# A change to a kernel

A Trainium2 kernel in raw Bass. Each change is traced through the code before it is run; then its result is given, and at the end why.

## The inputs

From the reference program:

~~~python
D_MODEL = 1024
BATCH = 1
SEQ = 256
DEPTH = 2
HEAD_DIM = 64
BRANCH_WIDTH = D_MODEL
N_BRANCH = 3
SSM_INNER = BRANCH_WIDTH
SSM_HEAD_DIM = 64
SSM_HEADS = SSM_INNER // SSM_HEAD_DIM
SSM_GROUPS = 4
SSM_HEADS_PER_GROUP = SSM_HEADS // SSM_GROUPS
SSM_STATE = 128
SSM_CONV_DIM = SSM_INNER + 2 * SSM_GROUPS * SSM_STATE
CONV_WIDTH = 4
SSD_CHUNK = 128
SWA_HEADS = BRANCH_WIDTH // HEAD_DIM
SWA_KV_HEADS = 4
SWA_GROUP = SWA_HEADS // SWA_KV_HEADS
SWA_WINDOW = 128
SWA_BLOCK = 128
FOX_HEADS = BRANCH_WIDTH // HEAD_DIM
FOX_BLOCK = 128
ROPE_THETA = 10000.0
NORM_EPS = 1e-6
IN_SIZES = (SSM_CONV_DIM, SSM_INNER, SSM_HEADS,
            SWA_HEADS * HEAD_DIM, SWA_KV_HEADS * HEAD_DIM, SWA_KV_HEADS * HEAD_DIM, BRANCH_WIDTH,
            FOX_HEADS * HEAD_DIM, FOX_HEADS * HEAD_DIM, FOX_HEADS * HEAD_DIM, FOX_HEADS, BRANCH_WIDTH,
            N_BRANCH * D_MODEL)
N_IN = sum(IN_SIZES)
DEPTH_2 = 1
MEM_LEN = 256
SSM_WIDTH = 512
SSM_GROUP = 16
SSM_STATE_2 = 64
def setup_inputs(seed=0):
    out = dict(first_inputs(seed))
    for name, value in second_inputs(seed + 1).items():
        if name != "x":
            out[name + "_2"] = value
    return out
def setup_inputs(seed=0):
    import zlib
    import numpy as np
    out = dict(_drawn_inputs(seed))
    spreads = {}
    factors = {'sinks': 3.731,
     'g_mem_2': 8.0,
     'lam_re_2': 64.0,
     'log_dt_2': 173.504,
     'c_im_2': 28.816,
     'g_q_2': 26.126,
     'g_k_2': 35.378,
     'g_qm_2': 6.594,
     'g_km_2': 7.961,
     'b_group_2': 52.976,
     'b_expert_2': 36.951,
     'lam_im_2': 8.0,
     'b_re_2': 8.0,
     'b_im_2': 8.0,
     'c_re_2': 8.0,
     'w_glu_2': 4.385,
     'g_ffn_2': 6.909}
    for name, (base, spread) in spreads.items():
        noise = np.random.default_rng([zlib.crc32(name.encode()), seed]).standard_normal(out[name].shape)
        drawn = base * np.exp(spread * noise) if base else spread * noise
        out[name] = __import__('jax').numpy.asarray(drawn.astype(out[name].dtype))
    for name, factor in factors.items():
        out[name] = (out[name] * factor).astype(out[name].dtype)
    return out
~~~

## The kernel

This version passes the check below. Parts that the changes do not touch are left out, as marked.

~~~python
from contextlib import ExitStack
from dataclasses import dataclass
import numpy as np
import concourse.bass as bass
from concourse import mybir
F32 = mybir.dt.float32
F32R = mybir.dt.float32r
BF16 = mybir.dt.bfloat16
I32 = mybir.dt.int32
ALU = mybir.AluOpType
ACT = mybir.ActivationFunctionType
AX = mybir.AxisListType.X
ADD, SUB, MUL, MAX, MIN = ALU.add, ALU.subtract, ALU.mult, ALU.max, ALU.min
P = 128
D = 1024
S = 256
T = S // P
KD = D // P
# ... lines 19 to 23 left out
LAYERS = 2
AHEAD = 3
PK = 2
CH = 512
# ... lines 28 to 33 stand in the diff
KVH = 4
# ... lines 35 to 41 left out
EXP, FF = 32, 512
NGRP, EPG = 4, 8
MORE = 3
# ... lines 45 to 48 left out
RING, LOOK = 8, 6
# ... lines 50 to 57 left out
UNITS = [(t, h) for t in range(T) for q in range(0, HEADS, 4) for h in (q, q + 1)]
# ... lines 59 to 69 left out
    for _ in main:
        pass
def run(steps):
    for _ in steps:
        pass
def idle(n):
    for _ in range(n):
# ... lines 77 to 82 left out
    def __call__(self, sem, by=1):
# ... lines 84 to 87 left out
        self.engine, self.sem, self.n = engine, sem, {}
        self.last = None
    def did(self, inst, sem=None, value=None):
        sem = self.sem if sem is None else sem
        if value is None:
            value = self.n.get(sem.name, 0) + 1
        self.n[sem.name] = value
        inst.then_inc(sem, 1)
        self.last = (sem, value)
    def prev(self):
        sem, value = self.last
        self.engine.wait_ge(sem, value)
class Banks:
    def __init__(self, slots):
        self.slots, self.at = slots, 0
# ... lines 103 to 117 left out
class Chunk:
    name: tuple
    lhs: tuple
    src: object
    n_k: int
    n: int
    out: str
    dst: object = None
    scale: object = None
    bias: object = None
    first: bool = False
# ... lines 129 to 134 stand in the diff
        starts = {}
        def sb(name, cols, dt=F32):
            starts[name] = -(-nc.sbuf_base // 32) * 32
            return ctx.enter_context(nc.sbuf_tensor(name, [P, cols], dt))
        def over_tile(name, cols, tile, skip=0, dt=F32R):
            return nc.alloc_sbuf_tensor_at(name, [P, cols], dt, offset=starts[tile] + 4 * skip)
        def sem(name):
            return ctx.enter_context(nc.semaphore(name))
        own_act, own_dve, own_pool = sem("act"), sem("dve"), sem("pool")
        in_consts, in_x, in_rows, in_mem, in_pos = (sem("in_" + n) for n in ("consts", "x", "rows", "mem", "pos"))
# ... lines 145 to 163 stand in the diff
        m_hi, m_lo, m_used = sem("m_hi_made"), sem("m_lo_made"), sem("m_used")
# ... lines 165 to 171 stand in the diff
        y_hi, y_lo = sb("y_hi", KD * S, F32R), sb("y_lo", KD * S, F32R)
        merged = sb("merged", T * D)
        R = [sb(f"r{i}", T * D) for i in range(11)]
# ... lines 175 to 181 stand in the diff
        maskbf = sb("masks_bf16", 3 * P, BF16)
# ... lines 183 to 186 left out
        ident, upto, ones_gt = consts[:, 0:128], consts[:, 128:256], consts[:, 256:512]
        ones, above = consts[:, 256:384], consts[:, 384:512]
        causal01 = consts[:, 128:256]
        causal_mask, window_mask = maskbf[:, 0:P], maskbf[:, P:3 * P]
        def tok(ap):
            return ap.rearrange("p (t c) -> p t c", t=T)
# ... lines 193 to 196 left out
        hT = tuple(by_k(a[:, :], KD) for a in (h_hi, h_lo))
        yT = tuple(by_k(a[:, :], KD) for a in (y_hi, y_lo))
        h_all, y_all = (by_k(over_tile(n + "_all", KD * S, n + "_hi", 0, F32)[:, :], KD) for n in ("h", "y"))
        at = [0]
# ... lines 201 to 211 stand in the diff
        es_b = stat(T * HEADS)
# ... lines 213 to 227 left out
        COLS1, COLS2 = d["cols_at"][0:2], d["cols_at"][2]
        ROWS1, ROWS2 = d["rows_at"][0:2], d["rows_at"][2]
        scaled_splits = [0]
        def split(tag, src, pair, n_k, ready=None, heads=None, col0=None, whole=False):
            scaled_splits[0] += col0 is not None and not whole
            return Split(tag, src, pair, n_k, ready, heads, col0, scaled_splits[0], whole)
        def cols_of(tag, w, c0, n, dst3, dcol, kind="plain", scale=None, lhs=hT, whole=False):
            got = []
            for o in range(0, n, CH):
                m = min(CH, n - o)
                got.append(Chunk((tag, o // CH), lhs, w[:, c0 + o:c0 + o + m], KD, m, kind,
                                 dst=lambda t, o=o, m=m: dst3[:, t, dcol + o:dcol + o + m], scale=scale, whole=whole))
            return got
        def mix_of(tag, y3, n_k, wg, wp, bias, first, lhs=None, **ready):
# ... lines 242 to 257 left out
        xbc = [tok(R[0][:, :]), tok(R[1][:, :])]
        za, kvb, qb, zb = tok(R[2][:, :]), tok(R[7][:, 0:D]), tok(R[6][:, :]), tok(R[8][:, :])
        cq, ck, cv, zc = (tok(R[i][:, :]) for i in range(4))
        y_a, y_b, y_c = (tok(R[i][:, :]) for i in (5, 8, 3))
# ... lines 262 to 272 left out
        q_rot = tok(R[9][:, :])
# ... lines 274 to 291 stand in the diff
                              gb[:, g0 + i * D:g0 + (i + 1) * D], i == 0, **ready)
# ... lines 293 to 310 left out
        def mix2(i, tag, y, wup, first=False, **ready):
            return mix_of((tag, 2), y, 4, w2[:, GATES2 + i * D:GATES2 + (i + 1) * D], d[wup], None, first, **ready)
        e2["memory"] = mix2(1, "dsa", y_dsa, "w_up_dsa", True, heads="dsa")
        e2["ssm"] = mix2(2, "mem", y_m, "w_up_mem", heads="mem")
# ... lines 315 to 333 stand in the diff
            return 8 if x == 0 else UNITS_OF if x < BLOCKS else 4
        def unit_halves(u):
            tiles = w_halves + [(y_hi, y_lo), (y_hi, y_lo), (h_hi, h_lo), (h_hi, h_lo)]
            hi, lo = tiles[u % RING]
# ... lines 338 to 345 left out
        ht = [tok(over_tile(f"ht_{n}", T * D, f"r{2 + i}")[:, :]) for i, n in enumerate(("hi", "lo"))]
        xt = [tuple(by_k(over_tile(f"xt_{n}{i}", KD * 2 * P, f"r{4 + 2 * i + j}")[:, :], KD) for j, n in enumerate(("hi", "lo"))) for i in range(2)]
# ... lines 348 to 356 left out
        both = bias_rows[0][:, 0:144].rearrange("p (q e) -> p q e", q=2 * T)
# ... lines 358 to 363 left out
        row_i = bias_rows[1][:, 4:4 + 2 * PAIRS].bitcast(I32)
# ... lines 365 to 375 stand in the diff
        @block.tensor
        def tensor_program(e):
            nx = Awaited()
            bulk, work, mixed, ssm_banks = Banks([0, 1, 2, 3]), Banks([4, 5, 6]), Banks([7]), Banks([4, 5, 6, 7])
            n_piece, n_used, n_bias = [0], [0], [0]
            def take(ring, key):
                b = ring.turn()
                uses[b] += 1
                if uses[b] > 1:
                    e.wait_ge(drained[b], uses[b] - 1)
                acc[key] = (b, uses[b])
                return b, banks[b]
            def await_drained(key):
                b, n = acc[key]
                e.wait_ge(drained[b], n)
# ... lines 391 to 409 left out
            def product(out_, stat_pair, mov_pair, first, last, shared=False):
                (sh, sl), (mh, ml) = stat_pair, mov_pair
                e.matmul(out_, sh, mh, start=first, stop=False, skip_group_check=shared)
                e.matmul(out_, sh, ml, start=False, stop=False, skip_group_check=shared)
                return e.matmul(out_, sl, mh, start=False, stop=last, skip_group_check=shared)
            def next_piece():
                n = n_piece[0]
                n_piece[0] += 1
                e.wait_ge(w_lo, n + 1)
                return (n,) + halves(n)
# ... lines 420 to 428 left out
            def dense(chunks):
                for c in chunks:
                    if c.split is not None:
# ... lines 432 to 446 stand in the diff
                            for k in range(PK):
# ... lines 448 to 460 left out
            def attention(tag, units, heads, dv, hs, keys_of, scores, v_of, p_buf, pT_buf):
                per_bank = min(CH // dv, heads)
                filled = {}
                for i in range(len(units) + 2):
# ... lines 465 to 480 left out
                    if i >= 2:
# ... lines 482 to 485 left out
                        for j in range(2):
# ... lines 487 to 498 left out
                            if filled[g] == per_bank:
                                done.then_inc(full[b], 1)
                    yield
            def mamba(l):
# ... lines 503 to 508 stand in the diff
                transposes(("b_tok", l), [bcT[:, g, 0:P] for g in range(GROUPS)])
                yield
                yield
                e.wait_ge(adt_ready, l + 1)
# ... lines 513 to 553 left out
            def window(l):
# ... lines 555 to 561 left out
                def scores(h, t, dst):
                    keys, par = (t + 1) * P, HD * (h % 2)
# ... lines 564 to 568 left out
                yield
# ... lines 570 to 593 stand in the diff
            def prepare():
                yield
                e.wait_ge(normed_made, nx(normed_made, T))
# ... lines 597 to 793 left out
        def vector_program(v):
# ... lines 795 to 797 left out
            def await_full(key):
                b, n = acc[key]
                v.wait_ge(full[b], n)
                return b, n, banks[b]
            def await_drained(key):
                b, n = acc[key]
                v.wait_ge(drained[b], n)
            def tt(out_, a, b, op, sem=None, value=None):
                o.did(v.tensor_tensor(out_, a, b, op), sem, value)
            def ts(out_, a, s1, s2, op0, op1=None, sem=None, value=None):
                o.did(v.tensor_scalar(out_, a, s1, s2, op0) if op1 is None else v.tensor_scalar(out_, a, s1, s2, op0, op1), sem, value)
            def stt(out_, a, s1, b, op0, op1, sem=None, value=None):
                o.did(v.scalar_tensor_tensor(out_, a, s1, b, op0, op1), sem, value)
# ... lines 811 to 833 left out
            def do_split(s):
# ... lines 835 to 847 left out
                for g in range(len(groups) + 1):
                    if g < len(groups):
                        k = groups[g][2]
                        b, n, bank = await_full(("split", s.tag, g))
                        if g >= 2:
                            v.wait_ge(split_made, 4 * s.order - 5 + g)
                        tt(by_k(scratch[2 + g % 2][:, 0:w * P], w), by_k(bank[:, 0:w * P], w), bc(small_cols[:, s.col0 + k:s.col0 + k + w], P), MUL, drained[b], n)
                    if g:
                        hi, lo = groups[g - 1][1]
# ... lines 857 to 863 stand in the diff
                        v.wait_ge(tanh_made, nx(tanh_made))
# ... lines 865 to 883 left out
            n_piece, n_fed = [0], [0]
# ... lines 885 to 890 left out
            def dense(chunks):
# ... lines 892 to 901 stand in the diff
                stt(r, x, -1.0, x, MUL, MAX, abs_made)
                v.wait_ge(exp_abs, nx(exp_abs))
# ... lines 904 to 920 left out
            def mamba(l):
                col = COLS1[l]
                for half in range(2):
# ... lines 924 to 939 left out
                    v.wait_ge(tanh_made, nx(tanh_made))
                    ts(R[3 + half][:, :], R[3 + half][:, :], 0.5, 0.5, MUL, ADD)
                    o.prev()
                    tt(R[half][:, :], R[half][:, :], R[3 + half][:, :], MUL, conv_ready)
# ... lines 944 to 950 stand in the diff
                stt(dt, dtr, 0.0, dt, MAX, ADD)
                o.prev()
                v.wait_ge(a_made, l + 1)
# ... lines 954 to 1020 left out
            def attention(tag, units, heads, dv, hs, keys_of, before, y3, stats_of, sink=None, gated=False):
                mx_all, sum_all = stats_of
                per_bank = min(CH // dv, heads)
                filled = {}
                for i in range(len(units) + 2):
                    if i < len(units):
                        t, h0 = units[i]
                        before(i, t, h0)
                        b, n, bank = await_full(("sc", tag, i))
                        c = t * heads + h0
                        mx = mx_all[:, c:c + hs + 1:hs]
                        o.did(v.tensor_reduce(mx, bank[:, 0:2 * keys_of(t)].rearrange("p (h k) -> p h k", h=2), AX, MAX))
                        o.prev()
                        if sink is not None:
                            tt(mx, mx, sink[:, h0:h0 + hs + 1:hs], MAX)
                            o.prev()
                        ts(mx, mx, -1.0, None, MUL, sem=max_made)
                    if i >= 2:
                        t, h0 = units[i - 2]
                        for j in range(2):
                            g = (t, (h0 + j * hs) // per_bank)
                            filled[g] = filled.get(g, 0) + 1
                            if filled[g] == per_bank:
                                first = g[1] * per_bank
                                finish(tag, g, t, first, i - 2, heads, dv, per_bank, y3, mx_all, sum_all, sink, gated)
                    yield
# ... lines 1047 to 1070 left out
            def window(l):
                await_drained(((("kv", l), 0), 1))
                for t in range(T):
# ... lines 1074 to 1076 left out
                    rope(k_dup[:, t, :, 0, :], kvb[:, t, 0:256].rearrange("p (g c) -> p g c", g=KVH), cosT[:, t, :], sinT[:, t, :],
# ... lines 1078 to 1107 stand in the diff
                o.prev()
# ... lines 1109 to 1461 left out
            def moe():
# ... lines 1463 to 1506 left out
                for t in range(T):
# ... lines 1508 to 1510 left out
                    o.prev()
# ... lines 1512 to 1522 stand in the diff
                weave(dense(L[l]["forget"]), forget(l), n_pieces(L[l]["forget"]), FORGET)
# ... lines 1524 to 1546 left out
        def scalar_program(a):
# ... lines 1548 to 1552 left out
            def await_full(key):
                b, n = acc[key]
                a.wait_ge(full[b], n)
                return b, banks[b]
            def await_drained(key):
                b, n = acc[key]
                a.wait_ge(drained[b], n)
# ... lines 1560 to 1580 left out
            def do_split(s):
# ... lines 1582 to 1587 left out
                for g, (hi, lo), k in groups_of(s):
                    if s.col0 is None:
                        b, bank = await_full(("split", s.tag, g))
                        a.copy(hi, by_k(bank[:, 0:w * P], w)).then_inc(half_made, 1)
                    else:
# ... lines 1593 to 1598 stand in the diff
                        if c.scale is None:
                            a.copy(c.dst(t), bank[:, 0:c.n]).then_inc(drained[b], 1)
                        else:
                            a.mul(c.dst(t), bank[:, 0:c.n], c.scale).then_inc(drained[b], 1)
# ... lines 1603 to 1626 left out
            def dense(chunks):
# ... lines 1628 to 1637 stand in the diff
                b, bank = await_full(key)
                a.copy(dst, bank).then_inc(drained[b], 1)
            def copy_blocks(key, yT_, n_k):
                w = min(4, n_k)
                for g in range(T * n_k // w):
                    t, k = divmod(g * w, n_k)
                    b, bank = await_full(key + (g,))
                    a.copy(yT_[:, k:k + w, t * P:(t + 1) * P], by_k(bank[:, 0:w * P], w)).then_inc(drained[b], 1)
            def exp_of_abs(r):
                a.wait_ge(abs_made, nx(abs_made))
                a.activation(r, r, ACT.Exp, scale=-1.0).then_inc(exp_abs, 1)
# ... lines 1649 to 1654 stand in the diff
                    yield
                for g in range(4):
                    t, k = divmod(4 * g, KD)
                    b, bank = await_full(("x_tok", l, g))
                    a.copy(x_tok[:, t, k * P:(k + 4) * P], bank[:, :]).then_inc(drained[b], 1)
# ... lines 1660 to 1685 left out
            def attention(tag, units, heads, dv, hs, keys_of, p_buf, pT_buf, stats_of, sink=False):
                mx_all, sum_all = stats_of
                per_bank = min(CH // dv, heads)
                filled = {}
                for i in range(len(units) + 2):
                    if i < len(units):
                        t, h0 = units[i]
                        keys, c = keys_of(t), t * heads + h0
                        a.wait_ge(max_made, nx(max_made))
                        b, bank = await_full(("sc", tag, i))
                        for j in range(2):
                            done = a.activation(p_buf[i % 2][:, j * keys:(j + 1) * keys], bank[:, j * keys:(j + 1) * keys], ACT.Exp,
                                                bias=mx_all[:, c + j * hs:c + j * hs + 1], accum_out=sum_all[:, c + j * hs:c + j * hs + 1])
                        done.then_inc(drained[b], 1)
                    if 1 <= i <= len(units):
                        n = 2 * keys_of(units[i - 1][0])
                        b, bank = await_full(("pt", tag, i - 1))
                        a.copy(pT_buf[(i - 1) % 2][:, 0:n], bank[:, 0:n]).then_inc(drained[b], 1)
                    if i >= 2 and sink:
                        t, h0 = units[i - 2]
                        for j in range(2):
                            g = (t, (h0 + j * hs) // per_bank)
                            filled[g] = filled.get(g, 0) + 1
                            if filled[g] == per_bank:
                                c = t * heads + g[1] * per_bank
                                a.wait_ge(sink_sum, nx(sink_sum))
                                a.activation(es_b[:, c:c + per_bank], es_b[:, c:c + per_bank], ACT.Exp).then_inc(sink_exp, 1)
                    yield
            p_4, pT_4 = [R[4][:, 0:CH], R[4][:, CH:2 * CH]], [R[4][:, 2 * CH:3 * CH], R[4][:, 3 * CH:4 * CH]]
            p_9, pT_9 = [R[9][:, 0:CH], R[9][:, CH:2 * CH]], [R[9][:, 2 * CH:3 * CH], R[9][:, 3 * CH:4 * CH]]
            def window(l):
# ... lines 1717 to 1722 left out
                yield from attention(("b", l), UNITS, HEADS, HD, 2, lambda t: (t + 1) * P, p_4, pT_4, att["b"], sink=True)
# ... lines 1724 to 1729 stand in the diff
                yield from attention(("c", l), UNITS, HEADS, HD, 2, lambda t: (t + 1) * P, p_4, pT_4, att["c"])
                yield
            def sin_cos(sn, cs, x, tmp):
                a.wait_ge(angle_made, nx(angle_made))
# ... lines 1734 to 1841 left out
            a.wait_ge(in_consts, 32)
            a.wait_ge(in_x, 32)
            for l in range(LAYERS):
                if l:
# ... lines 1846 to 1851 stand in the diff
                weave(dense(L[l]["forget"]), forget(l), n_pieces(L[l]["forget"]), FORGET)
# ... lines 1853 to 1870 left out
            moe()
# ... lines 1872 to 1877 stand in the diff
                tmc = R[8][:, D:2 * D].rearrange("p (a i c) -> p a i c", a=2, i=4)
# ... lines 1879 to 1908 left out
            def moe():
                for t in range(T):
                    g.wait_ge(ht_hi_made, t + 1)
                    g.tensor_tensor(by_k(ht[1][:, t, :], KD), apart(normed3[:, t, :], KD), by_k(ht[0][:, t, :].bitcast(F32), KD), SUB).then_inc(ht_lo_made, 1)
# ... lines 1913 to 1923 stand in the diff
                    n_fed[0] += 1
                    if n >= 6 + n_halved:
# ... lines 1926 to 1941 stand in the diff
            def load_rows(l):
# ... lines 1943 to 1945 left out
                r0 = ROWS1[l]
# ... lines 1947 to 1961 left out
            def ssm():
# ... lines 1963 to 1967 left out
                for k in range(4):
# ... lines 1969 to 1974 left out
                    if k == 1:
                        s.wait_ge(states_ready, 2)
# ... lines 1977 to 1988 stand in the diff
                else:
                    weave(dense(L[l]["last"]), prepare(), n_pieces(L[l]["last"]), PREPARE)
            r0 = ROWS2["small"]
# ... lines 1992 to 2032 left out
                s.dma_start(out[t * P:(t + 1) * P, :], x3[:, t, :]).then_inc(stored, 16)
# ... lines 2034 to 2040 stand in the diff
# ... lines 2041 to 2051 left out
    c[:, 1056:1064] = np.arange(8, 0, -1)
# ... lines 2053 to 2058 stand in the diff
    from concourse.bass_utils import run_bass_kernel_spmd as run
# ... lines 2060 to 2062 left out
    cols, at = [], []
# ... lines 2064 to 2075 left out
    rows, rat = [], []
    def addr(v):
        r0 = sum(len(x) for x in rows)
# ... lines 2079 to 2098 left out
    arrays = {"x": a["x"][0], "w_in": a["w_in"], "w_proj": a["w_proj"], "w_out": a["w_out"],
              "consts": shape_constants(), "cols": np.concatenate(cols, 1), "rows": np.concatenate(rows)[None, :],
# ... lines 2101 to 2106 stand in the diff
        arrays[n] = a[n + "_2"][0]
    feed, d = {}, {}
    for n, v in arrays.items():
        v = np.ascontiguousarray(v)
# ... lines 2111 to 2116 stand in the diff
    r = run(nc, [feed], core_ids=[0])
    return r.results[0]["out_x"].reshape(1, S, D)
~~~

## The check

Each version is built for the chip and then run in the instruction-level simulator with its race detector on. The run must end, and the outputs must be finite and agree with the reference within bounds. A version can fail by a data race, a semaphore race, a deadlock, NaN or inf, wrong values, a read of memory that it has not written, or a refusal by the build. The simulator fills memory that was never written with NaN and refuses most reads of bytes that still belong to an earlier tile.

## Change 1, to the kernel above

~~~diff
--- before.py
+++ after.py
@@ -28,6 +28,7 @@
 EPS = 1e-6
 NEG = -1e30
 XBC, ZA, DT, KV, ZB = 0, 2048, 3072, 4112, 4624
+NARROW = 32
 QB, CQ, CK, CV, CF, CZ, GATES = 3088, 5648, 6672, 7696, 8720, 8736, 9760
 N_IN = GATES + 3 * D
 HEADS, HD = 16, 64
@@ -129,6 +130,7 @@
     split: object = None
     needs: object = None
     whole: bool = False
+    pk: int = PK
 def build(nc, d, out):
     ctx = ExitStack()
     with ctx:
@@ -145,19 +147,20 @@
         in_rows2, in_final, in_glu, in_router, stored = (sem(n) for n in ("in_rows2", "in_final", "in_glu", "in_router", "stored"))
         in_raw = [sem(f"in_raw{i}") for i in range(6)]
         in_bias = [sem(f"in_bias{i}") for i in range(2)]
+        in_gates, gates_stored = sem("in_gate_bias"), sem("gate_bias_stored")
         in_quarter = [sem(f"in_quarter{i}") for i in range(2)]
         w_hi, w_lo, w_used, bias_used = sem("w_hi_made"), sem("w_lo_made"), sem("w_used"), sem("bias_used")
         full = [sem(f"full{i}") for i in range(8)]
         drained = [sem(f"drained{i}") for i in range(8)]
-        squares_summed, rs_guess, tanh_made, half_made, exp_abs, a_made, sink_exp, ya_squared, exp_soft, trig_made, dt5_made, rad_made, gelu_tanh, glu_tanh, gate_silu = (
-            sem(n) for n in ("squares_summed", "rs_guess", "tanh_made", "half_made", "exp_abs", "a_made", "sink_exp", "ya_squared", "exp_soft",
+        squares_summed, rs_guess, tanh_made, half_made, gates_hi, cum_made, exp_abs, a_made, sink_exp, ya_squared, exp_soft, trig_made, dt5_made, rad_made, gelu_tanh, glu_tanh, gate_silu = (
+            sem(n) for n in ("squares_summed", "rs_guess", "tanh_made", "half_made", "gates_hi_made", "cum_made", "exp_abs", "a_made", "sink_exp", "ya_squared", "exp_soft",
                              "trig_made", "dt5_made", "rad_made", "gelu_tanh", "glu_tanh", "gate_silu"))
         var_made, abs_made, max_made, sink_sum, conv_made, ya_made, soft_in, angle_made, rad_in, gelu_in, scaled_made = (
             sem(n) for n in ("var_made", "abs_made", "max_made", "sink_sum", "conv_made", "ya_made", "soft_in", "angle_made", "rad_in", "gelu_in", "scaled_made"))
-        masks_made, normed_made, split_made, conv_ready, adt_ready, xds_ready, lhs_ready, m_ready = (
-            sem(n) for n in ("masks_made", "normed_made", "split_made", "conv_ready", "adt_ready", "xds_ready", "lhs_ready", "m_ready"))
-        y_a_ready, rope_ready, bias_mat, merged_ready, rot_ready, sel_ready, y_dsa_done, heads_ready, v_ready, states_ready, gelu_ready, y_ssm_done = (
-            sem(n) for n in ("y_a_ready", "rope_ready", "bias_mat", "merged_ready", "rot_ready", "sel_ready", "y_dsa_done", "heads_ready",
+        masks_made, gates_lo, normed_made, split_made, conv_ready, adt_ready, xds_ready, lhs_ready, m_ready = (
+            sem(n) for n in ("masks_made", "gates_lo_made", "normed_made", "split_made", "conv_ready", "adt_ready", "xds_ready", "lhs_ready", "m_ready"))
+        y_a_ready, rope_ready, lf_ready, merged_ready, rot_ready, sel_ready, y_dsa_done, heads_ready, v_ready, states_ready, gelu_ready, y_ssm_done = (
+            sem(n) for n in ("y_a_ready", "rope_ready", "lf_ready", "merged_ready", "rot_ready", "sel_ready", "y_dsa_done", "heads_ready",
                              "v_ready", "states_ready", "gelu_ready", "y_ssm_done"))
         quarter_scaled, quarter_used, x_final = sem("quarter_scaled"), sem("quarter_used"), sem("x_final")
         in_moe = [sem(f"in_moe{i}") for i in range(6)]
@@ -165,7 +168,7 @@
         in_gain, ht_hi_made, ht_lo_made, mask_ready, slots_ready = (sem(n) for n in ("in_gain", "ht_hi_made", "ht_lo_made", "mask_ready", "slots_ready"))
         more_ready, hid_hi_made = (sem(n) for n in ("more_ready", "hid_hi_made"))
         scattered, in_y = ([sem(f"{n}{i}") for i in range(2)] for n in ("scattered", "in_y"))
-        consts = sb("consts", 1408)
+        consts = sb("consts", 1280)
         small_cols = sb("small_cols", d["cols"].shape[1])
         x_t = sb("x", T * D)
         h_hi, h_lo = sb("h_hi", KD * S, F32R), sb("h_lo", KD * S, F32R)
@@ -175,7 +178,8 @@
         w_raw = sb("w_raw", 6 * PK * CH)
         w_halves = [(sb(f"w_hi{i}", PK * CH, F32R), sb(f"w_lo{i}", PK * CH, F32R)) for i in range(4)]
         bias_rows = [sb(f"bias{i}", CH) for i in range(2)]
-        small = sb("small", 1792)
+        small = sb("small", 1856)
+        picks = sb("picks", 17, F32R)
         rows = sb("rows", 80)
         scratch = [sb(f"scratch{i}", CH) for i in range(4)]
         idbf = sb("ident_bf16", P, BF16)
@@ -201,11 +205,15 @@
         def stat(n):
             a = small[:, at[0]:at[0] + n]
             at[0] += n
-            if at[0] > 1792:
+            if at[0] > 1856:
                 raise ValueError("statistics area is full")
             return a
         nrm = (stat(2 * T), stat(T), stat(T), stat(T))
-        dtr, fr_, dt, adt, z_a, q_a, lf, z_f, q_f = (tok(stat(32)) for _ in range(9))
+        dt, adt, z_a, q_a, z_f, q_f = (tok(stat(32)) for _ in range(6))
+        lf2 = tok(stat(T * 64))
+        lf = lf2[:, :, 0:16]
+        narrow = tok(stat(T * NARROW))
+        dtr, fr_ = narrow[:, :, 0:16], narrow[:, :, 16:32]
         na, decs = stat(16), stat(32)
         ss8, r8, tmp8 = stat(8), stat(8), stat(8)
         att = {n: (stat(T * h), stat(T * h)) for n, h in (("b", HEADS), ("c", HEADS), ("dsa", 8), ("mem", 4))}
@@ -274,18 +282,23 @@
         k_dup = R[7][:, D:2 * D].rearrange("p (t g u c) -> p t g u c", t=T, g=KVH, u=2)
         k_flat = tok(R[7][:, D:2 * D])
         qT, kT_b, kT_c = by_k(R[6][:, :], KD), by_k(R[10][:, 0:D], KVH), by_k(R[7][:, :], KD)
-        lf_mats = [R[10][:, 3 * i * P:3 * (i + 1) * P] for i in range(4)]
+        cum = over_tile("cum", S, "r10", D)[:, :]
         mem3, memT = tok(R[7][:, :]), by_k(R[5][:, :], KD)
+        G = 3 * D // P
+        gates_raw = merged[:, 0:LAYERS * G]
+        gates_half = [over_tile(f"gates_{n}", LAYERS * G, "merged", (i + 1) * P)[:, :] for i, n in enumerate(("hi", "lo"))]
+        bias_halves = [over_tile(f"bias_halves{i}", CH, f"bias{i}")[0:2, :] for i in range(2)]
         L = []
         for l in range(LAYERS):
-            w, wp, gb, g0, c = d["w_in"][l], d["w_proj"][l], d["rows"], ROWS1[l] + 80, COLS1[l]
+            w, wp, gb, g0, c = d["w_in"][l], d["w_proj"][l], d["gate_rows"], l * 3 * D, COLS1[l]
             e = {}
             e["h"] = split(("h", l), normed, hT, KD, col0=c["norm"])
-            e["first"] = cols_of(("dt", l), w, DT, 16, dtr, 0) + cols_of(("xbc0", l), w, XBC, D, xbc[0], 0)
+            thin = Chunk(("narrow", l), hT, d["w_narrow"][l], KD, NARROW, "turned", dst=scratch[0][0:NARROW, 0:S], pk=KD)
+            e["first"] = [thin] + cols_of(("xbc0", l), w, XBC, D, xbc[0], 0)
             e["mamba"] = (cols_of(("xbc1", l), w, XBC + D, D, xbc[1], 0) + cols_of(("za", l), w, ZA, D, za, 0, "silu")
                           + cols_of(("qb", l), w, QB, D, qb, 0, scale=HD ** -0.5) + cols_of(("kv", l), w, KV, CH, kvb, 0)
                           + cols_of(("zb", l), w, ZB, D, zb, 0, "silu"))
-            e["window"] = (cols_of(("cf", l), w, CF, 16, fr_, 0) + cols_of(("cq", l), w, CQ, D, cq, 0, scale=HD ** -0.5)
+            e["window"] = (cols_of(("cq", l), w, CQ, D, cq, 0, scale=HD ** -0.5)
                            + cols_of(("ck", l), w, CK, D, ck, 0) + cols_of(("cv", l), w, CV, D, cv, 0) + cols_of(("zc", l), w, CZ, D, zc, 0, "silu"))
             def mix(i, tag, y, **ready):
                 return mix_of((tag, l), y, KD, w[:, GATES + i * D:GATES + (i + 1) * D], wp[i],
@@ -315,19 +328,22 @@
         e2["last"] = mix2(0, "ssm", None, "w_up_ssm", lhs=(ysT,)) + out_of("out2", d["w_out_2"], (merged_ready, 8 * LAYERS + 8), whole=True)
         e2["ffn"] = split("ffn", normed3, (h_all,), KD, whole=True)
         pieces = []
-        def add_pieces(src, n_k, n):
-            for k0 in range(0, n_k, PK):
-                pieces.append((src[k0 * P:(k0 + PK) * P, :], n))
+        def add_pieces(c):
+            if c.pk == KD:
+                pieces.append((c.src.rearrange("p (k n) -> p k n", k=KD), c.n, KD))
+                return
+            for k0 in range(0, c.n_k, PK):
+                pieces.append((c.src[k0 * P:(k0 + PK) * P, :].rearrange("(k p) n -> p k n", p=P), c.n, PK))
         def n_pieces(chunks):
-            return sum(c.n_k // PK for c in chunks)
+            return sum(c.n_k // c.pk for c in chunks)
         for l in range(LAYERS):
             for stage in ("first", "mamba", "window", "forget", "last"):
                 for c in L[l][stage]:
-                    add_pieces(c.src, c.n_k, c.n)
+                    add_pieces(c)
         n_halved = len(pieces)
         for stage in ("kmv", "q", "sparse", "memory", "ssm", "last"):
             for c in e2[stage]:
-                add_pieces(c.src, c.n_k, c.n)
+                add_pieces(c)
         def first_unit(x):
             return 0 if x == 0 else UNITS_OF * x - 4
         def units_in(x):
@@ -365,11 +381,12 @@
         unit_row, token_row, index_row = consts[:, 1088:1216], consts[:, 1216:1218], consts[:, 1218:1250]
         def halves(n):
             hi, lo = w_halves[n % 4]
-            cols = pieces[n][1]
-            return tuple(a[:, 0:PK * cols].rearrange("p (k n) -> p k n", k=PK) for a in (hi, lo))
+            _, cols, k = pieces[n]
+            return tuple(a[:, 0:k * cols].rearrange("p (k n) -> p k n", k=k) for a in (hi, lo))
         def raw_of(n):
             c = (n % 6) * PK * CH
-            return w_raw[:, c:c + PK * pieces[n][1]].rearrange("p (k n) -> p k n", k=PK)
+            _, cols, k = pieces[n]
+            return w_raw[:, c:c + k * cols].rearrange("p (k n) -> p k n", k=k)
         acc, used_at, last_pv = {}, {}, {}
         uses = [0] * 8
         block = ctx.enter_context(nc.Block())
@@ -432,15 +449,24 @@
                         do_split(c.split)
                     if c.needs is not None:
                         await_split(c.needs)
+                    if c.out == "turned":
+                        b, bank = take(bulk, (c.name, 0))
+                        n, hi, lo = next_piece()
+                        for k in range(KD):
+                            done = product(bank[0:c.n, 0:S], (hi[:, k, :], lo[:, k, :]), tuple(a[:, k, :] for a in c.lhs), k == 0, k == KD - 1)
+                        done.then_inc(full[b], 1)
+                        used_at[n] = (full[b], acc[(c.name, 0)][1])
+                        yield
+                        continue
                     got = [take(bulk, (c.name, t)) for t in range(T)]
                     if c.bias is not None:
                         slot = n_bias[0] % 2
                         n_bias[0] += 1
                         e.wait_ge(in_bias[slot], 16 * ((n_bias[0] + 1) // 2))
                         for b, bank in got:
-                            done = e.matmul(bank[:, 0:c.n], ones[0:1, :], bias_rows[slot][0:1, 0:c.n], start=True, stop=False)
+                            done = e.matmul(bank[:, 0:c.n], picks[0:2, 16:17].to_broadcast([2, P]), bias_halves[slot][:, 0:c.n], start=True, stop=False)
                         done.then_inc(bias_used, 1)
-                    for k0 in range(0, c.n_k, PK):
+                    for k0 in range(0, c.n_k, c.pk):
                         n, hi, lo = (whole_piece if c.whole else next_piece)()
                         ends = k0 + PK == c.n_k
                         for t, (b, bank) in enumerate(got):
@@ -503,6 +529,12 @@
                 for half in range(2):
                     await_drained((((f"xbc{half}", l), 1), 1))
                     transposes(("raw", l, half), blocks_of(xbc[half], KD))
+                    if half == 0:
+                        await_drained((("narrow", l), 0))
+                        b, bank = take(work, ("thin", l))
+                        for t in range(T):
+                            done = e.transpose(bank[:, t * NARROW:(t + 1) * NARROW], scratch[0][0:NARROW, t * P:(t + 1) * P], ident[0:NARROW, 0:NARROW])
+                        done.then_inc(full[b], 1)
                     yield from idle(5)
                 e.wait_ge(conv_ready, 2 * l + 2)
                 transposes(("x_tok", l), [xT[:, k, t * P:(t + 1) * P] for t in range(T) for k in range(KD)])
@@ -570,24 +602,24 @@
             def forget(l):
                 await_drained(((("cq", l), 1), 1))
                 transposes(("qTc", l), blocks_of(cq, KD))
+                e.wait_ge(lf_ready, l + 1)
+                b, bank = take(work, ("cum", l))
+                for r0 in (0, 64):
+                    e.matmul(bank[r0:r0 + 64, 0:P], lf2[:, 0, :], upto, start=True, stop=True)
+                    e.matmul(bank[r0:r0 + 64, P:S], lf2[:, 0, :], ones, start=True, stop=False)
+                    done = e.matmul(bank[r0:r0 + 64, P:S], lf2[:, 1, :], upto, start=False, stop=True)
+                done.then_inc(full[b], 1)
                 yield
                 await_drained(((("ck", l), 1), 1))
                 transposes(("kTc", l), blocks_of(ck, KD))
                 yield
                 await_drained(("kTc", l, 3))
+                await_drained(("cum", l))
                 def scores(h, t, dst):
                     keys, par = (t + 1) * P, HD * (h % 2)
                     e.matmul(dst, qT[par:par + HD, h // 2, t * P:(t + 1) * P], kT_c[par:par + HD, h // 2, 0:keys], start=True, stop=False)
-                    bm = lf_mats[mats[0] % 4]
-                    mats[0] += 1
-                    e.wait_ge(bias_mat, nx(bias_mat))
-                    if t == 0:
-                        e.matmul(dst, upto, bm[:, 0:P], start=False, stop=False)
-                        return e.matmul(dst, idbf[:, :], causal_mask, start=False, stop=True)
-                    e.matmul(dst, upto, bm[:, P:3 * P], start=False, stop=False)
-                    e.matmul(dst[:, 0:P], ones, bm[:, 0:P], start=False, stop=False)
-                    return e.matmul(dst[:, P:2 * P], idbf[:, :], causal_mask, start=False, stop=True)
-                mats = [0]
+                    e.matmul(dst, picks[par:par + 64, h:h + 1].to_broadcast([64, P]), cum[par:par + 64, 0:keys], start=False, stop=False)
+                    return e.matmul(dst[:, t * P:(t + 1) * P], idbf[:, :], causal_mask, start=False, stop=True)
                 yield from attention(("c", l), UNITS, HEADS, HD, 2, lambda t: (t + 1) * P, scores, lambda h, b: cv[:, b, h * HD:(h + 1) * HD],
                                      [R[4][:, 0:CH], R[4][:, CH:2 * CH]], [R[4][:, 2 * CH:3 * CH], R[4][:, 3 * CH:4 * CH]])
                 yield
@@ -857,7 +889,7 @@
                         v.wait_ge(half_made, nx(half_made))
                         tt(lo, by_k(scratch[2 + (g - 1) % 2][:, 0:w * P], w), hi.bitcast(F32), SUB, split_made)
             def evict(c):
-                for t in range(T):
+                for t in range(T if c.out != "turned" else 0):
                     if c.out == "silu":
                         e_t = scratch[n_silu[0] % 2]
                         n_silu[0] += 1
@@ -892,10 +924,10 @@
                 for c in chunks:
                     if c.split is not None:
                         do_split(c.split)
-                    for k0 in range(0, c.n_k, PK):
+                    for k0 in range(0, c.n_k, c.pk):
                         feed(n_piece[0] + AHEAD)
                         n_piece[0] += 1
-                        if k0 + PK == c.n_k:
+                        if k0 + c.pk == c.n_k:
                             evict(c)
                         yield
             def log1p_exp_neg_abs(r, x, z, q):
@@ -944,7 +976,7 @@
                     yield
                 yield
                 v.wait_ge(in_rows, 16 * (l + 1))
-                await_drained(((("dt", l), 0), 1))
+                await_drained(("thin", l))
                 tt(dtr, dtr, dt_bias.unsqueeze(1).to_broadcast([P, T, 16]), ADD)
                 o.prev()
                 log1p_exp_neg_abs(dt, dtr, z_a, q_a)
@@ -1078,30 +1110,27 @@
                          KVH, R[10][:, 0:256].rearrange("p (h c) -> p h c", h=KVH))
                     o.did(v.tensor_copy(k_dup[:, t, :, 1, :], k_dup[:, t, :, 0, :]), rope_ready)
                     yield
-                await_drained(((("cf", l), 0), 1))
                 tt(fr_, fr_, f_bias.unsqueeze(1).to_broadcast([P, T, 16]), ADD)
                 o.prev()
                 log1p_exp_neg_abs(lf, fr_, z_f, q_f)
                 stt(lf, fr_, 0.0, lf, MIN, SUB)
+                o.prev()
+                o.did(v.tensor_copy(lf2[:, :, 32:48], lf), lf_ready)
                 yield
                 yield
                 await_drained(((("zb", l), 1), 1))
                 yield from attention(("b", l), UNITS, HEADS, HD, 2, lambda t: (t + 1) * P, lambda i, t, h0: None, y_b, att["b"], sink=sinks, gated=True)
                 yield
             def forget(l):
-                yield
-                yield
-                def mats(i, t, h0):
-                    for j in range(2):
-                        h = h0 + 2 * j
-                        bm = lf_mats[(2 * i + j) % 4]
-                        if t == 0:
-                            ts(bm[:, 0:P], above, lf[:, 0, h:h + 1], None, MUL, sem=bias_mat)
-                        else:
-                            ts(bm[:, 0:P], above, lf[:, 0, h:h + 1], None, MUL)
-                            ts(bm[:, P:3 * P], ones_gt, lf[:, 1, h:h + 1], None, MUL, sem=bias_mat)
+                v.wait_ge(cum_made, l + 1)
+                b, n, bank = await_full(("cum", l))
+                for r0 in (32, 96):
+                    lo = cum[r0:r0 + 32, :]
+                    stt(lo, bank[r0:r0 + 32, 0:S], -1.0, lo.bitcast(F32), MUL, SUB, *((drained[b], n) if r0 == 96 else ()))
+                yield
+                yield
                 await_drained(((("zc", l), 1), 1))
-                yield from attention(("c", l), UNITS, HEADS, HD, 2, lambda t: (t + 1) * P, mats, y_c, att["c"], gated=True)
+                yield from attention(("c", l), UNITS, HEADS, HD, 2, lambda t: (t + 1) * P, lambda i, t, h0: None, y_c, att["c"], gated=True)
                 yield
             def sin_cos(x, n, tmp):
                 ts(n, x, TURNS, ROUND, MUL, ADD)
@@ -1512,11 +1541,16 @@
                     stt(x3[:, t, :], yt[:, 1, :], top2[:, t:t + 1], x3[:, t, :], MUL, ADD, x_final)
             v.wait_ge(in_consts, 32)
             o.did(v.tensor_copy(maskbf[:, 0:3 * P], consts[:, 512:896]))
+            o.did(v.tensor_copy(picks[:, :], consts[:, 1250:1267]))
+            o.did(v.memset(lf2, 0.0))
             o.did(v.tensor_copy(idbf[:, :], ident), masks_made)
             v.wait_ge(in_x, 32)
             for l in range(LAYERS):
                 normalize(x3, normed)
                 do_split(L[l]["h"])
+                if l == 0:
+                    v.wait_ge(gates_hi, 1)
+                    tt(gates_half[1], gates_raw, gates_half[0].bitcast(F32), SUB, gates_lo)
                 run(dense(L[l]["first"]))
                 weave(dense(L[l]["mamba"]), mamba(l), n_pieces(L[l]["mamba"]), MAMBA)
                 weave(dense(L[l]["window"]), window(l), n_pieces(L[l]["window"]), WINDOW)
@@ -1593,6 +1627,12 @@
                         await_drained(("split", s.tag, g))
                         a.copy(hi, by_k(scratch[2 + g % 2][:, 0:w * P], w)).then_inc(half_made, 1)
             def evict(c):
+                if c.out == "turned":
+                    for key in silus[-2:]:
+                        await_drained(key)
+                    b, bank = await_full((c.name, 0))
+                    a.copy(c.dst, bank[0:c.n, 0:S]).then_inc(drained[b], 1)
+                    return
                 for t in range(T):
                     if c.out == "plain":
                         b, bank = await_full((c.name, t))
@@ -1628,10 +1668,10 @@
                 for c in chunks:
                     if c.split is not None:
                         do_split(c.split)
-                    for k0 in range(0, c.n_k, PK):
+                    for k0 in range(0, c.n_k, c.pk):
                         feed(n_piece[0] + AHEAD)
                         n_piece[0] += 1
-                        if k0 + PK == c.n_k:
+                        if k0 + c.pk == c.n_k:
                             evict(c)
                         yield
             def copy_out(key, dst):
@@ -1649,6 +1689,9 @@
             def mamba(l):
                 for half in range(2):
                     copy_blocks(("raw", l, half), raw_c[half], KD)
+                    if half == 0:
+                        b, bank = await_full(("thin", l))
+                        a.copy(narrow, tok(bank[:, 0:T * NARROW])).then_inc(drained[b], 1)
                     yield from idle(4)
                     a.wait_ge(conv_made, nx(conv_made))
                     a.activation(R[3 + half][:, :], R[half][:, :], ACT.Tanh, scale=0.5).then_inc(tanh_made, 1)
@@ -1724,6 +1767,8 @@
                 yield
             def forget(l):
                 copy_blocks(("qTc", l), qT, KD)
+                b, bank = await_full(("cum", l))
+                a.mul(cum, bank[:, 0:S], -1.0).then_inc(cum_made, 1)
                 yield
                 copy_blocks(("kTc", l), kT_c, KD)
                 yield
@@ -1846,6 +1891,9 @@
                     await_drained(((("out", l - 1), 1), 1))
                 rms_factor(x3, normed)
                 do_split(L[l]["h"])
+                if l == 0:
+                    a.wait_ge(in_gates, 16 * LAYERS)
+                    a.copy(gates_half[0], gates_raw).then_inc(gates_hi, 1)
                 run(dense(L[l]["first"]))
                 weave(dense(L[l]["mamba"]), mamba(l), n_pieces(L[l]["mamba"]), MAMBA)
                 weave(dense(L[l]["window"]), window(l), n_pieces(L[l]["window"]), WINDOW)
@@ -1872,6 +1920,20 @@
         @block.gpsimd
         def pool_program(g):
             o = Own(g, own_pool)
+            def gate_biases():
+                g.wait_ge(gates_lo, 1)
+                for i in range(2):
+                    for m in range(LAYERS):
+                        g.dma_start(d["gate_rows"][i:i + 1, m * 3 * D:(m + 1) * 3 * D].rearrange("a (p g) -> p (a g)", p=P), gates_half[i][:, m * G:(m + 1) * G]).then_inc(gates_stored, 16)
+                g.wait_ge(gates_stored, 32 * LAYERS)
+                n = 0
+                for l in range(LAYERS):
+                    for c in L[l]["forget"] + L[l]["last"]:
+                        if c.bias is not None:
+                            if n >= 2:
+                                g.wait_ge(bias_used, n - 1)
+                            g.dma_start(bias_halves[n % 2][:, 0:c.n], c.bias).then_inc(in_bias[n % 2], 16)
+                            n += 1
             def scale_quarter(k):
                 at_ = (R[9], R[7])[k % 2]
                 c0, c1 = (at_[:, j * CH:(j + 1) * CH].rearrange("p (i c) -> p i c", i=4) for j in (2, 3))
@@ -1913,11 +1975,12 @@
                 for x in range(BLOCKS - 1):
                     store_rows(x)
                 store_rows(BLOCKS - 1)
+            gate_biases()
             run(ssm())
             moe()
         @block.sync
         def sync_program(s):
-            n_piece, n_fed, n_bias = [0], [0], [0]
+            n_piece, n_fed = [0], [0]
             def feed(upto):
                 while n_fed[0] <= min(upto, len(pieces) - 1):
                     n = n_fed[0]
@@ -1926,16 +1989,10 @@
                         s.wait_ge(*used_at[n - 6])
                     elif n >= 6:
                         s.wait_ge(w_lo, n - 5)
-                    s.dma_start(raw_of(n), pieces[n][0].rearrange("(k p) n -> p k n", p=P)).then_inc(in_raw[n % 6], 16)
+                    s.dma_start(raw_of(n), pieces[n][0]).then_inc(in_raw[n % 6], 16)
             def dense(chunks):
                 for c in chunks:
-                    if c.bias is not None:
-                        slot = n_bias[0] % 2
-                        if n_bias[0] >= 2:
-                            s.wait_ge(bias_used, n_bias[0] - 1)
-                        n_bias[0] += 1
-                        s.dma_start(bias_rows[slot][0:1, 0:c.n], c.bias).then_inc(in_bias[slot], 16)
-                    for k0 in range(0, c.n_k, PK):
+                    for k0 in range(0, c.n_k, c.pk):
                         feed(n_piece[0] + AHEAD + 2)
                         n_piece[0] += 1
                         yield
@@ -1977,12 +2034,15 @@
                         s.dma_start(R[0][:, :].rearrange("p (k n) -> p k n", k=4), d["w_glu"].rearrange("(k p) n -> p k n", p=P)).then_inc(in_glu, 16)
                 yield
                 yield
-            s.dma_start(consts[:, 0:1408], d["consts"]).then_inc(in_consts, 16)
+            s.dma_start(consts[:, 0:1280], d["consts"]).then_inc(in_consts, 16)
             s.dma_start(small_cols[:, :], d["cols"]).then_inc(in_consts, 16)
             for t in range(T):
                 s.dma_start(x_t[:, t * D:(t + 1) * D], d["x"][t * P:(t + 1) * P, :]).then_inc(in_x, 16)
             for l in range(LAYERS):
                 load_rows(l)
+                if l == 0:
+                    for m in range(LAYERS):
+                        s.dma_start(gates_raw[:, m * G:(m + 1) * G], d["rows"][:, ROWS1[m] + 80:ROWS1[m] + 80 + 3 * D].rearrange("a (p g) -> p (a g)", p=P)).then_inc(in_gates, 16)
                 run(dense(L[l]["first"] + L[l]["mamba"] + L[l]["window"] + L[l]["forget"]))
                 if l < LAYERS - 1:
                     run(dense(L[l]["last"]))
@@ -2034,7 +2094,7 @@
             s.wait_ge(stored, 16 * T)
 def shape_constants():
     i = np.arange(P)
-    c = np.zeros((P, 1408), np.float32)
+    c = np.zeros((P, 1280), np.float32)
     c[:, 0:128] = np.eye(P)
     c[:, 128:256] = i[:, None] <= i[None, :]
     c[:, 256:384] = 1.0
@@ -2053,6 +2113,8 @@
     c[:, 1088:1216] = np.arange(1, P + 1)
     c[:, 1216:1218] = 2 * (i[:, None] + P * np.arange(T)) + 1
     c[:, 1218:1250] = np.arange(EXP)
+    c[:, 1250:1266] = i[:, None] % 32 == np.arange(16)
+    c[:, 1266] = 1.0
     return c
 def kernel(**inputs):
     import concourse.bacc as bacc
@@ -2101,6 +2163,8 @@
               "b_re": b_pad["re"], "b_im": b_pad["im"], "c_re": c_pad["re"], "c_im": c_pad["im"],
               "mem": a["mem_2"][0], "pos": a["positions_2"],
               "pos_col": a["positions_2"].reshape(T, P).T}
+    thin = np.concatenate([a["w_in"][:, :, c:c + 16] for c in (DT, CF)], 2)
+    arrays["w_narrow"] = thin.reshape(LAYERS, KD, P, NARROW).transpose(0, 2, 1, 3).reshape(LAYERS, P, KD * NARROW)
     for n in ("w_in", "w_out"):
         arrays[n + "_2"] = a[n + "_2"][0]
     for n in ("w_mem_kv", "w_glu", "w_up_ssm", "w_up_dsa", "w_up_mem", "w_group", "w_expert", "w_gate", "w_up", "w_down"):
@@ -2111,6 +2175,7 @@
         feed["in_" + n] = v
         d[n] = nc.dram_tensor("in_" + n, v.shape, mybir.dt.from_np(v.dtype), kind="ExternalInput").ap()
     d["cols_at"], d["rows_at"] = at, rat
+    d["gate_rows"] = nc.dram_tensor("gate_rows", (2, LAYERS * 3 * D), F32R, kind="Internal").ap()
     d["y_rows"] = nc.dram_tensor("y_rows", (2 * S, D), F32, kind="Internal").ap()
     out = nc.dram_tensor("out_x", (S, D), F32, kind="ExternalOutput").ap()
     build(nc, d, out)
~~~

### Trace

1. Hunks in order.
 - `NARROW = 32`, field `pk`.
 - Semaphores added for gate biases and cum; `lf_ready` replaces `bias_mat`.
 - `consts` 1408 to 1280, `small` 1792 to 1856, new F32R `picks`.
 - Stat views: `lf2` of 2x64, `narrow` of 2x32 holding `dtr`, `fr_`.
 - `cum` over r10 from column 1024; gate tiles over `merged`; `bias_halves` over the bias tiles.
 - Chunk `thin` replaces the dt and cf chunks.
 - `pieces`, `halves`, `raw_of` carry k.
 - PE: "turned" path, two-row bias product, thin transposes, cum products, new forget scores.
 - Vector: no evict for turned, lf copy, residual of cum, gate low half.
 - Scalar: turned evict, thin copy, cum copy, gate high half.
 - Pool takes over bias loads through DRAM `gate_rows`; sync loads the raw gate biases and no longer feeds biases.
 - Host: pick constants, `w_narrow`, internal DRAM tensor.

2. Space. consts loses 512 bytes per partition, small gains 256, picks needs 68 (96 padded), so SBUF shrinks. Statistics: nine 32s (288) become six 32s plus 128 plus 64, which is 384; growth is 96 against 64 more room. Does the area overflow? That needs 32 columns of former slack; the remaining `stat` calls are partly left out, so the total cannot be formed. Constants used reach 1267, below 1280.

3. Thin piece. `w_narrow[l]` is [128, 256], viewed as k=8, n=32; `raw_of` takes 256 of the 1024 columns and `halves` 8*32=256. PE, vector, scalar and sync each yield once for it: PE by `continue`, the others by `range(0, 8, 8)`. `n_pieces` counts 8//8=1. PE runs 8 products, 32 stationary columns, 256 moving columns, into `bank[0:32, 0:256]`, 1 KiB in one bank. Only the last carries `full[b]`, and `used_at[n]` names that same value. Does some ring wait need `w_used` for it? The visible consumer form is `*used_at[...]`, and a separate `n_used` exists; the remaining feed lines are left out.

4. Thin eviction. Vector's evict loops 0 times, scalar does `a.copy(c.dst, bank[0:c.n, 0:S])` with one drained increment. At layer 0 `silus` has nothing to wait for; at layer 1 it waits for the last two, one per scratch parity. PE awaits key `(("narrow", l), 0)`, the key it took. The two transposes read [32,128] and write [128,32] at columns 0 and 32; the Trainium skill's PSUM page says `first_mm` clears bits and not data, so the second leaves the first intact. Could a za silu overwrite scratch[0] before the transposes? xbc1 gives 8 pieces before za, while scalar waits full `("thin", l)` in its first mamba step. Closed, given the left-out weave starts its steps early.

5. Work banks in mamba: the raw groups take four turns of the ring, thin takes the next; scalar copies them in that order, one drained each. `narrow` is fully written (64 columns) before vector's `await_drained(("thin", l))`; `fr_` is read later in window by the same engine.

6. Removing cf moves cq four pieces earlier, and cq overwrites R[0], an earlier mamba tile. Can scalar write it while vector still reads it? The first cq chunk needs window piece 3; vector feeds index `n_piece + AHEAD`, so piece 3's low half is made at window step 0, after the mamba weave. PE waits `w_lo` for it before `full`, and scalar waits `full`. The order holds. PE's own mamba reads precede in its program; its matmuls complete in order.

7. lf. `memset(lf2, 0.0)` covers columns 16:32 and 48:64; lf goes to 0:16 and a copy to 32:48, after `o.prev()`, with `lf_ready`. PE waits l+1. Products fill rows 0:64 and 64:128, a stationary of 64 columns each. Columns 0:128 get upto on block 0; columns 128:256 get ones on block 0 plus upto on block 1, an inclusive cumulative sum. The start at 128:256 clears bits of the first group, already complete; nothing later accumulates there. The second tile writes other quadrants.

8. cum. Scalar writes -sum rounded to F32R on all 128 rows, then `cum_made`. Vector waits it and replaces rows 32:64 and 96:128 by `-bank - hi`, starts 32 and 96, legal. Only the second releases `drained[b]`; DVE is FIFO. Scalar and vector reads of the bank are ordered by `cum_made`, so no collision. PE awaits drained cum before scores. Is r10 columns 1024:1280 still used? kT_b stops at 1024, and the old matrices occupied 0:1536 in this phase; other window users are left out.

9. Cycle? PE's second forget step may need bank cum freed by vector; vector's first forget step needs only `cum_made`, from PE's first step and scalar's first step. That step waits cq drained and `lf_ready`, both from window. No cycle.

10. Scores. For h odd, par=64: picks rows 64+h and 96+h are 1 since i%32==h; they meet hi row 64+h and lo row 96+h. For h=15 these are 79 and 111. For par=0, rows h and 32+h. The sum is -cum_k. The old term was cum_q-cum_k; cum_q is constant over a softmax row and there is no sink in "c", so it cancels. The mask lands at 0:128 for t=0 and 128:256 for t=1. Both heads in a bank have equal parity, so their K=64 products share a row tile.

11. Gate biases. G=24, 3072=128*24, both ways the layout is (p g). `in_gates` reaches 32; scalar makes hi at merged columns 128:176, vector lo at 256:304, raw at 0:48: disjoint. Pool waits `gates_lo`, stores 4 DMAs, waits 64, and only then loads. Load n waits `bias_used >= n-1`; PE waits 16,16,32,32 per slot. Bias product: K=2, ones in column 1266, so hi+lo. The chunk order forget then last for each layer matches PE's.

12. Could merged be overwritten while the stores read it? Gate mixing follows a bias product, which follows `gates_stored` 64. Whether `normed` shares merged is on a left-out line. Pool's ssm starts after all bias loads; PE issues those products without a printed need of pool, so no cycle shows. Setting: all F32R operands of matmul are written as F32R (DMA from F32R DRAM, copies, mul, tensor_tensor, stt).

13. Riskiest new access is the early reuse of merged for gate halves; it closes by `g.wait_ge(gates_stored, 32 * LAYERS)` before any bias load. Next is cq's earlier write, closed by `feed(n_piece[0] + AHEAD)`. What remains rests on left-out lines (statistics slack, `normed`). The forecast is a pass.

Verdict before the run: it passes the check (chance of passing: 80 in 100).

### Result

The version passed the check. It also gave the right result on a Trainium2 chip.

## Why change 1 passed

A near version failed with a data race:

~~~text
PsumBankConflict: PSUM bank conflict (core 0): PE WRITE(bank5) and the earlier PE WRITE(bank5) both use PSUM bank 5, partitions 0-31, and nothing orders them: the earlier instruction is PE instruction #1392 and engine PE is only synchronized with PE instructions through #1349. PSUM collision: two Tensor Engine matmuls from different row tiles (stationary operands at SBUF partitions 64 and 0, tiling mode 64x128) write the same PSUM bank quadrant (partitions 0-127 and 0-127) without ordering. The PE array runs different row tiles of one tiling mode concurrently; on trn2 this is NRT error 1004 (PSUM_COLLISION) at 4 or more fp32 columns per matmul and silently wrong sums at 1-2 columns.
[cut]
~~~

From that version to this one:

~~~diff
--- before.py
+++ after.py
@@ -283,5 +283,5 @@
         k_flat = tok(R[7][:, D:2 * D])
         qT, kT_b, kT_c = by_k(R[6][:, :], KD), by_k(R[10][:, 0:D], KVH), by_k(R[7][:, :], KD)
-        cum = over_tile("cum", S, "r10", D)[0:64, :]
+        cum = over_tile("cum", S, "r10", D)[:, :]
         mem3, memT = tok(R[7][:, :]), by_k(R[5][:, :], KD)
         G = 3 * D // P
@@ -605,7 +605,9 @@
                 e.wait_ge(lf_ready, l + 1)
                 b, bank = take(work, ("cum", l))
-                e.matmul(bank[0:64, 0:P], lf2[:, 0, :], upto, start=True, stop=True)
-                e.matmul(bank[0:64, P:S], lf2[:, 0, :], ones, start=True, stop=False)
-                e.matmul(bank[0:64, P:S], lf2[:, 1, :], upto, start=False, stop=True).then_inc(full[b], 1)
+                for r0 in (0, 64):
+                    e.matmul(bank[r0:r0 + 64, 0:P], lf2[:, 0, :], upto, start=True, stop=True)
+                    e.matmul(bank[r0:r0 + 64, P:S], lf2[:, 0, :], ones, start=True, stop=False)
+                    done = e.matmul(bank[r0:r0 + 64, P:S], lf2[:, 1, :], upto, start=False, stop=True)
+                done.then_inc(full[b], 1)
                 yield
                 await_drained(((("ck", l), 1), 1))
@@ -617,5 +619,5 @@
                     keys, par = (t + 1) * P, HD * (h % 2)
                     e.matmul(dst, qT[par:par + HD, h // 2, t * P:(t + 1) * P], kT_c[par:par + HD, h // 2, 0:keys], start=True, stop=False)
-                    e.matmul(dst, picks[0:64, h:h + 1].to_broadcast([64, P]), cum[:, 0:keys], start=False, stop=False)
+                    e.matmul(dst, picks[par:par + 64, h:h + 1].to_broadcast([64, P]), cum[par:par + 64, 0:keys], start=False, stop=False)
                     return e.matmul(dst[:, t * P:(t + 1) * P], idbf[:, :], causal_mask, start=False, stop=True)
                 yield from attention(("c", l), UNITS, HEADS, HD, 2, lambda t: (t + 1) * P, scores, lambda h, b: cv[:, b, h * HD:(h + 1) * HD],
@@ -1123,5 +1125,7 @@
                 v.wait_ge(cum_made, l + 1)
                 b, n, bank = await_full(("cum", l))
-                stt(cum[32:64, :], bank[32:64, 0:S], -1.0, cum[32:64, :].bitcast(F32), MUL, SUB, drained[b], n)
+                for r0 in (32, 96):
+                    lo = cum[r0:r0 + 32, :]
+                    stt(lo, bank[r0:r0 + 32, 0:S], -1.0, lo.bitcast(F32), MUL, SUB, *((drained[b], n) if r0 == 96 else ()))
                 yield
                 yield
@@ -1765,5 +1769,5 @@
                 copy_blocks(("qTc", l), qT, KD)
                 b, bank = await_full(("cum", l))
-                a.mul(cum, bank[0:64, 0:S], -1.0).then_inc(cum_made, 1)
+                a.mul(cum, bank[:, 0:S], -1.0).then_inc(cum_made, 1)
                 yield
                 copy_blocks(("kTc", l), kT_c, KD)
@@ -2110,5 +2114,5 @@
     c[:, 1216:1218] = 2 * (i[:, None] + P * np.arange(T)) + 1
     c[:, 1218:1250] = np.arange(EXP)
-    c[0:64, 1250:1266] = i[0:64, None] % 32 == np.arange(16)
+    c[:, 1250:1266] = i[:, None] % 32 == np.arange(16)
     c[:, 1266] = 1.0
     return c
~~~

The easiest place to break was `scores` in `forget`. For odd `h`, `par` is 64, so the `qT[par:par + HD, ...]` product has K=64 and its stationary operand starts at partition 64. The near version followed it with `picks[0:64, h:h + 1]` against `cum[:, 0:keys]`, whose stationary operand starts at partition 0, into the same `dst`. These are two row tiles of one tiling mode in one PSUM bank. The message reports stationary operands at partitions 64 and 0, mode 64x128, both writing bank 5; the pair is likely these two products.

This version uses `picks[par:par + 64, ...]` and `cum[par:par + 64, 0:keys]`, so both K=64 products start at `par`. That needs a second copy of the data: the loop `for r0 in (0, 64)` fills both halves of the bank, `a.mul(cum, bank[:, 0:S], -1.0)` copies all rows, vector replaces rows 32:64 and 96:128 with the residual, and the pick constants fill all 128 rows. A unit's heads, `h0` and `h0 + 2`, have equal parity.

The rule is stated by the message and by the Trainium skill's PSUM page: different row tiles of one tiling mode may not write one bank quadrant at the same time, and program order on PE does not prevent it.

The trace in hindsight. The forecast was right. Step 10 decided it: "Both heads in a bank have equal parity, so their K=64 products share a row tile", together with rows 79 and 111 for h=15. Step 12 is false in "PE issues those products without a printed need of pool": each waits on `in_bias`, which only Pool's loads now increment; they do not need Pool's `ssm`. Step 13 ranked the `merged` reuse riskiest and left out the row tiles. Steps 2, 3, 4, 8 and 12 rested partly on left-out lines. For this build and run the pass settles the statistics slack, the ring wait for the thin piece, the weave timing, the use of r10 and whether `normed` disturbs `merged`.

To carry over. When a K=64 product is added to a PSUM group, check that its stationary operand starts at the same partition as the other K=64 products into that bank, for both head parities, and that its data is filled in both halves.
